# A change to a kernel

A Trainium2 kernel in raw Bass. Each change is traced through the code before it is run; then its result is given, and at the end why.

## The inputs

From the reference program:

~~~python
D_MODEL = 1024
BATCH = 1
SEQ = 2048
DEPTH = 1
DEC_BATCH = 8
DEC_SEQ = 8
PAST_LEN = 16384
PAGE_SIZE = 128
N_MIXERS = 2
SSM_WIDTH = D_MODEL // 2
SSM_GROUP = 16
SSM_GROUPS = SSM_WIDTH // SSM_GROUP
SSM_STATE = 64
SGU_WIDTH = D_MODEL
SGU_HEADS = 8
SGU_HEAD_DIM = SGU_WIDTH // SGU_HEADS
CHUNK = 128
N_EXPERT_GROUPS = 4
EXPERTS_PER_GROUP = 4
N_EXPERTS = N_EXPERT_GROUPS * EXPERTS_PER_GROUP
TOP_K = 2
D_EXPERT = D_MODEL // 4
EPS = 1e-6
kernel_name = "hybrid_s5_sgu_hmoe_step"
_drawn_inputs = setup_inputs
def setup_inputs(seed: int = 0) -> dict:
    key = jax.random.key(seed)
    ks = jax.random.split(key, 32)
    f32 = jnp.float32
    n = jnp.arange(SSM_STATE, dtype=f32)
    return {
        "x_prompt": _normal(ks[0], (BATCH, SEQ, D_MODEL), 1.0),
        "x_sample": _normal(ks[1], (DEC_BATCH, DEC_SEQ, D_MODEL), 1.0),
        "state_ssm_re": _normal(ks[2], (DEC_BATCH, SSM_GROUPS, SSM_STATE), 0.1),
        "state_ssm_im": _normal(ks[3], (DEC_BATCH, SSM_GROUPS, SSM_STATE), 0.1),
        "norm_mix": 1.0 + _normal(ks[4], (DEPTH, D_MODEL), 0.05),
        "norm_ffn": 1.0 + _normal(ks[5], (DEPTH, D_MODEL), 0.05),
        "norm_final": 1.0 + _normal(ks[6], (D_MODEL,), 0.05),
        "ssm_w_in": _normal(ks[7], (D_MODEL, SSM_WIDTH), D_MODEL ** -0.5),
        "ssm_lambda_re": -0.5 + _normal(ks[8], (SSM_GROUPS, SSM_STATE), 0.01),
        "ssm_lambda_im": math.pi * n[None, :] + _normal(ks[9], (SSM_GROUPS, SSM_STATE), 0.01),
        "ssm_log_step": jax.random.uniform(ks[10], (SSM_GROUPS,), f32, math.log(1e-3), math.log(1e-1)),
        "ssm_b_re": _normal(ks[11], (SSM_GROUPS, SSM_STATE, SSM_GROUP), (2 * SSM_GROUP) ** -0.5),
        "ssm_b_im": _normal(ks[12], (SSM_GROUPS, SSM_STATE, SSM_GROUP), (2 * SSM_GROUP) ** -0.5),
        "ssm_c_re": _normal(ks[13], (SSM_GROUPS, SSM_GROUP, SSM_STATE), (2 * SSM_STATE) ** -0.5),
        "ssm_c_im": _normal(ks[14], (SSM_GROUPS, SSM_GROUP, SSM_STATE), (2 * SSM_STATE) ** -0.5),
        "ssm_d": 1.0 + _normal(ks[15], (SSM_GROUPS, SSM_GROUP), 0.1),
        "ssm_w_out": _normal(ks[16], (SSM_WIDTH, 2 * D_MODEL), SSM_WIDTH ** -0.5),
        "sgu_w_in": _normal(ks[17], (D_MODEL, 2 * SGU_WIDTH), D_MODEL ** -0.5),
        "sgu_norm_g": 1.0 + _normal(ks[18], (SGU_WIDTH,), 0.05),
        "sgu_norm_b": _normal(ks[19], (SGU_WIDTH,), 0.02),
        "sgu_w_s": _normal(ks[20], (SGU_HEADS, CHUNK, CHUNK), CHUNK ** -0.5),
        "sgu_b_s": 1.0 + _normal(ks[21], (SGU_HEADS, CHUNK), 0.1),
        "sgu_w_out": _normal(ks[22], (SGU_WIDTH, D_MODEL), SGU_WIDTH ** -0.5),
        "moe_router_group": _normal(ks[23], (DEPTH, D_MODEL, N_EXPERT_GROUPS), D_MODEL ** -0.5),
        "moe_router_expert": _normal(ks[24], (DEPTH, D_MODEL, N_EXPERTS), D_MODEL ** -0.5),
        "moe_w_gate": _normal(ks[25], (DEPTH, N_EXPERTS, D_MODEL, D_EXPERT), D_MODEL ** -0.5),
        "moe_w_up": _normal(ks[26], (DEPTH, N_EXPERTS, D_MODEL, D_EXPERT), D_MODEL ** -0.5),
        "moe_w_down": _normal(ks[27], (DEPTH, N_EXPERTS, D_EXPERT, D_MODEL), D_EXPERT ** -0.5),
    }
def setup_inputs(seed=0):
    import zlib
    import numpy as np
    out = dict(_drawn_inputs(seed))
    spreads = {}
    factors = {}
    for name, (base, spread) in spreads.items():
        noise = np.random.default_rng([zlib.crc32(name.encode()), seed]).standard_normal(out[name].shape)
        drawn = base * np.exp(spread * noise) if base else spread * noise
        out[name] = jnp.asarray(drawn.astype(out[name].dtype))
    for name, factor in factors.items():
        out[name] = (out[name] * factor).astype(out[name].dtype)
    return out
~~~

## The kernel

This version passes the check below. Parts that the changes do not touch are left out, as marked.

~~~python
from contextlib import ExitStack
import concourse.bass as bass
from concourse import mybir
F32 = mybir.dt.float32
I32 = mybir.dt.int32
U32 = mybir.dt.uint32
F32R = mybir.dt.float32r
ALU = mybir.AluOpType
ACT = mybir.ActivationFunctionType
AX = mybir.AxisListType.X
ds = bass.ds
P = 128
D = 1024
SEQ, DECB, DECS = 2048, 8, 8
L = 8
NCH = DECB + SEQ // L
NP_CH = SEQ // L
NT = NCH * L
KD = D // P
W = 512
G, GC, ST = 32, 16, 64
PR = G // 2
CB = W // P
TT = -(-NT // P)
# ... lines 25 to 27 left out
DE = 256
SLOTS = (2 * NT + NE * (P - 1)) // P
EPS = 1e-6
# ... lines 31 to 35 left out
EW = KD * 2 * DE + (DE // P) * D
CUTS, UP_CUTS = 3, 2
CW = EW // CUTS
PIECES = KD + 1
# ... lines 40 to 43 left out
COLS, REC = NE * TT, 5
TOKEN, SUM_AT, OUT_AT, CW_, ROOT = range(REC)
# ... lines 46 to 57 left out
RING = 8
AHEAD = 4
BIG = 65536.0
def hybrid_kernel(nc, x_rows, x_first, x_cols, s0, par, bc_in, d_in, gmix, gffn, gfin, w_in, w_out, w_route,
# ... lines 62 to 67 left out
    with outer:
        scope = [outer]
        def sb(name, shape, dt=F32):
            return scope[0].enter_context(nc.sbuf_tensor(name, shape, dt))
# ... lines 72 to 75 left out
        pbig = outer.enter_context(nc.psum_tensor("pbig", [P, 8, 512], F32))
        ident = sb("ident", [P, P])
# ... lines 78 to 83 left out
        recs = sb("recs", [P, SLOTS, REC])
        rr = sb("rr", [P, TT])
        gf_p = sb("gf_p", [P, KD])
        ctrl = sb("ctrl", [1, 4 * SLOTS], I32)
        power = sb("power", [P, 1])
        gst = ExitStack()
        scope[0] = gst
        wr_sb = sb("wr_sb", [P, KD, 32])
        umix = ExitStack()
        scope[0] = umix
        U = sb("U", [P, G, NCH])
# ... lines 95 to 97 left out
        E = sb("E", [P, 2, PR, L * GC])
        tabs = sb("tabs", [P, 2224])
        BC = tabs[:, 0:1024].rearrange("p (a r c) -> p a r c", a=4, c=GC)
        BB = tabs[:, 1024:1536].rearrange("p (a r c) -> p a r c", a=2, c=GC)
# ... lines 102 to 114 left out
        epsc = sb("epsc", [P, 1])
# ... lines 116 to 174 left out
        fold = sb("fold", [P, 32])
# ... lines 176 to 202 left out
        WL = sb("WL", [P, 2 * EW], F32R)
        est = ExitStack()
        scope[0] = est
        xg = [sb(f"xg{r}", [P, D]) for r in range(RING)]
        xgH = [sb(f"xgH{b}", [P, KD, P], F32R) for b in range(2)]
        xgL = [sb(f"xgL{b}", [P, KD, P], F32R) for b in range(2)]
        sl = sb("sl", [P, DE])
        hh = [sb(f"hh{b}", [P, DE]) for b in range(2)]
        hTH = [sb(f"hTH{b}", [P, 2, P], F32R) for b in range(2)]
        hTL = [sb(f"hTL{b}", [P, 2, P], F32R) for b in range(2)]
        fo = [sb(f"fo{r}", [P, D]) for r in range(4)]
# ... lines 214 to 233 stand in the diff
        def early(t, n=2):
            return isinstance(t, int) and t < n
        def used(eng, t):
            return eng.value_load(ctrl[0:1, ds(C_AT + t, 1)], min_val=0, max_val=EW) != SKIP
        def unused(eng, t):
            return eng.value_load(ctrl[0:1, ds(C_AT + t, 1)], min_val=0, max_val=EW) == SKIP
# ... lines 240 to 251 left out
        def _(sp):
# ... lines 253 to 268 left out
            sp.dma_start(PAR[:, :, :], par).then_inc(S["par_in"], 16)
            sp.dma_start(gm_sb[:, :], gmix).then_inc(S["gm_in"], 16)
# ... lines 271 to 274 left out
            for dst_, src in ((BC[:, :, :, :], bc_in), (s0_sb[:, :, :, :], s0), (d_sb[:, :], d_in)):
                sp.dma_start(dst_, src).then_inc(S["bc_in"], 16)
# ... lines 277 to 279 left out
            sp.dma_start(gf_p[:, :], gffn).then_inc(S["rt_in"], 16)
            sp.dma_start(wr_sb[:, :, :], w_route).then_inc(S["rt_in"], 16)
# ... lines 282 to 298 left out
            sp.dma_start(w2[:, :, :], w_out).then_inc(S["wout_in"], 16)
            sp.wait_ge(S["sq_done"], TA)
            sp.dma_start(gl_b, gfin.partition_broadcast(P)).then_inc(S["gl_in"], 16)
# ... lines 302 to 333 left out
            def c_load(t):
                b, rows = t % 2, rows_of(t)
                if t >= 2:
                    sp.wait_ge(S["x2_done"], t - 1)
                sp.dma_start(cut(xr[b], rows)[:, :], x_rows[t * P:t * P + rows, :]).then_inc(S[f"xr_in{b}"], 16)
            def c_store(t):
                b, rows = t % 2, rows_of(t)
                sp.wait_ge(S["x2_done"], t + 1)
# ... lines 342 to 349 left out
            sp.wait_ge(S["w2_lo"], CB)
            sp.wait_ge(S["w2_hi"], CB)
# ... lines 352 to 364 left out
            for e in range(1, NE):
                for c in range(CUTS):
                    src = w_gu[e][:, c * CW:(c + 1) * CW] if c < UP_CUTS else w_dn[e]
                    sp.wait_ge(S["lo_split"], PIECES * (e - 1) + END[c])
                    sp.dma_start(WR[:, c * CW:(c + 1) * CW], src).then_inc(S[f"wts{c}"], 16)
        @block.gpsimd
        def _(pool):
            ch = Chain(pool, S["pool_chain"])
            ch(pool.memset(ident[:, :], 0.0))
# ... lines 374 to 380 stand in the diff
                                  pattern=[[1, P]], channel_multiplier=-1))
            pool.wait_ge(S["bc_in"], 48)
            for n in range(G // 8):
                p = slice(2 * n * GC, (2 * n + 1) * GC)
                pool.tensor_tensor(kd[p, :, :], ident[p, 2 * n * GC:(2 * n + 1) * GC].unsqueeze(1).to_broadcast([GC, 8, GC]),
# ... lines 386 to 445 left out
            pool.wait_ge(S["rl_evac"], TT)
            pool.wait_ge(S["st_stored"], 16)
            pool.wait_ge(S["dchc"], NC * TT)
# ... lines 449 to 452 left out
            def fetch(t):
                if t == 1:
                    pool.wait_ge(S["tab_ready"], 16)
                    pool.wait_ge(S["ctl_done"], 1)
                col = pool.value_load(ctrl[0:1, C_COL + t:C_COL + t + 1], min_val=0, max_val=REC * (COLS - 1)) if t else 0
                pool.tensor_copy(recs[:, t, :], tab[:, :, :].rearrange("p c w -> p (c w)")[:, ds(col, REC)]).then_inc(S["rec_set"], 1)
                pool.wait_ge(S["rec_set"], t + 1)
            def gather(t):
                r, q = t % RING, t % 4
# ... lines 462 to 465 left out
                if t >= RING:
                    pool.wait_ge(S["fo_done_e"], t - RING + 1)
                    pool.wait_ge(S[f"as{q}"], 16 * (t // 4) - 16)
                pool.indirect_dma_start(xg[r][:, :], None, x2D,
# ... lines 470 to 473 left out
            def sum_gather(t):
                pool.wait_ge(S["xgt_done"], 2 * t + 2)
                pool.wait_ge(S[f"as{t % 4}"], 16 * (t // 4))
                pool.indirect_dma_start(xg[t % RING][:, :], None, sumD,
                                        bass.IndirectOffsetOnAxis(ap=recs_u[:, t, OUT_AT:OUT_AT + 1], axis=0),
                                        bounds_check=NT - 1, oob_is_err=False).then_inc(S[f"ag{t % 4}"], 16)
            def sum_scatter(t):
# ... lines 481 to 486 stand in the diff
                    pool.wait_ge(S["fo_done_e"], t - 1)
                b = t % 2
# ... lines 489 to 498 stand in the diff
                if s >= 2:
                    sum_scatter(s - 2)
                if s >= 3:
                    out_scatter(s - 3)
                gather(s + AHEAD)
# ... lines 504 to 522 stand in the diff
                else:
                    with pool.If(unused(pool, s + AHEAD)):
                        drain(s, s + AHEAD)
                    with pool.Else():
                        step(s)
                        rest(s + 1)
            for t in range(AHEAD):
                gather(t)
# ... lines 531 to 536 stand in the diff
            act.activation(sm[:, 0, :], PAR[:, 2, :], ACT.Exp).then_inc(S["act_small"], 1)
            act.wait_ge(S["dch"], 2)
            act.activation(sm[:, 3, :], sm[:, 1, :], ACT.Exp).then_inc(S["act_small"], 1)
            act.activation(sm[:, 4, :], sm[:, 1, :], ACT.Exp, scale=float(L)).then_inc(S["act_small"], 1)
            def x_hi(t):
# ... lines 542 to 546 left out
            def x_root(t):
# ... lines 548 to 551 left out
                act.activation(xrow[b][0:rows, :], xrow[b][0:rows, :], ACT.Square, accum_out=asq[0:rows, t:t + 1]).then_inc(S["sq_done"], 1)
                act.wait_ge(S["sq_done"], t + 1)
                act.activation(rin[0:rows, t:t + 1], asq[0:rows, t:t + 1], ACT.Sqrt, scale=1.0 / D, bias=epsc[0:rows, :]).then_inc(S["std_done"], 1)
            def w1_hi(k):
                act.wait_ge(S[f"win{k}"], 16)
                act.activation(w1H[:, k, :], w1[:, k, :], ACT.Copy, scale=gm_sb[:, k:k + 1]).then_inc(S["w1_hi"], 1)
            def spread(q):
                act.wait_ge(S["tr_done"], q + 1)
                bank = pbig[:, 4 + q % 4, :]
                if q == 0:
                    act.wait_ge(S["w1_lo"], KD)
# ... lines 563 to 567 left out
            def x_scale(t):
# ... lines 569 to 575 left out
                act.activation(us[0:rows, :, L - 1 - j, :], pbig[0:rows, t % 4, :].rearrange("p (g c) -> p g c", c=GC), ACT.Copy,
                               scale=rin[0:rows, t:t + 1]).then_inc(S["us_done"], 1)
# ... lines 578 to 587 left out
            act.wait_ge(S["gm_in"], 16)
            x_hi(0)
            w1_hi(0)
            w1_hi(1)
            act.wait_ge(S["c_g1"], 1)
            act.activation(AN[:, 3, :, :], AN[:, 1, :, :], ACT.Sin).then_inc(S["act_small"], 1)
# ... lines 594 to 600 stand in the diff
                    x_hi(t + 1)
                x_root(t)
                if t == 7:
                    spread(0)
                if t in (L + 2, L + 3):
# ... lines 606 to 625 left out
            def w2_hi(n):
                act.activation(w2H[n][:, :, :], w2[:, :, n * 512:(n + 1) * 512], ACT.Copy).then_inc(S["w2_hi"], 1)
            def c_y_hi(t, part):
# ... lines 629 to 635 left out
                if t >= 2 and part == 0:
                    act.wait_ge(S["a_done"], 4 * t - 4)
                if part == 0:
                    act.activation(ysH[b][:, 0:CB - 1, 0:rows], yflat[:, 0:CB - 1, t * P:t * P + rows], ACT.Copy).then_inc(S["ys_hi"], 1)
                else:
                    act.activation(ysH[b][:, CB - 1, 0:rows], ylast[:, t * P:t * P + rows], ACT.Copy).then_inc(S["ys_hi"], 1)
            def b_head(r):
                act.activation(Sc[r % SB][:, :, 0:DECB], s0_sb[:, :, r, :], ACT.Copy).then_inc(S["sp_head"], 1)
            def cl_turned(h):
                r = slice(8 * h, 8 * h + 8)
                act.activation(CLn[:, r, :], CL[:, 0, r, GC:(L + 1) * GC], ACT.Copy, scale=-1.0).then_inc(S["cl_neg"], 1)
# ... lines 647 to 665 left out
            act.wait_ge(S["wout_in"], 16)
# ... lines 667 to 676 left out
            def c_gate(t):
                rows = P if t < TF else LAST
                if t >= 1:
                    act.wait_ge(S["x2_done"], t)
                    act.wait_ge(S["ssq_done"], t)
                for n in range(2):
                    act.wait_ge(S["a_done"], 4 * t + 1 + n)
                    act.activation(sg[0:rows, n * 512:(n + 1) * 512], pbig[0:rows, 2 + n, :], ACT.Sigmoid).then_inc(S["sig_done"], 1)
# ... lines 685 to 700 left out
            def c_routed(t):
# ... lines 702 to 704 left out
                act.activation(logit[0:rows, t, :], pbig[0:rows, 6, 256:276], ACT.Copy,
                               scale=rr[0:rows, t:t + 1]).then_inc(S["rl_evac"], 1)
# ... lines 707 to 712 left out
            def cut_hi(to, c):
                if c < UP_CUTS:
                    for k in range(4 * c, 4 * c + 4):
                        act.activation(WH[:, ds(to + k * 2 * DE, 2 * DE)], WR[:, k * 2 * DE:(k + 1) * 2 * DE], ACT.Copy,
                                       scale=gf_p[:, k:k + 1]).then_inc(S["hi_split"], 1)
                else:
                    act.activation(WH[:, ds(to + c * CW, CW)], WR[:, c * CW:(c + 1) * CW], ACT.Copy).then_inc(S["hi_split"], 1)
# ... lines 720 to 742 left out
            act.wait_ge(S["ctl_done"], 1)
# ... lines 744 to 749 left out
            def e_silu(s, b):
                act.wait_ge(S["gu_done"], s + 1)
                if not early(s, 1):
                    act.wait_ge(S["h_done"], s)
                else:
                    act.wait_ge(S["rec_set"], 1)
                act.activation(sl[:, :], pbig[:, 6, 0:DE], ACT.Silu, scale=recs[:, s, ROOT:ROOT + 1]).then_inc(S["sl_done"], 1)
            def e_ht_hi(s, b):
                act.wait_ge(S["ht_done"], s + 1)
                if not early(s):
                    act.wait_ge(S["dn_done"], s)
                act.activation(hTH[b][:, :, :], pbig[:, 7, 0:2 * P].rearrange("p (a m) -> p a m", a=2), ACT.Copy).then_inc(S["ht_hi"], 1)
            def e_square(s, b, r):
                act.wait_ge(S["dn_evac"], s + 1)
                if not early(s, 1):
                    act.wait_ge(S["acc_sq"], s)
                if not early(s):
                    act.wait_ge(S["root_set"], s - 1)
                act.activation(pbig[:, 2:4, :], xg[r][:, :].rearrange("p (a m) -> p a m", a=2), ACT.Square,
                               accum_out=ess[:, b:b + 1]).then_inc(S["acc_sq"], 1)
            def e_words(s):
                return (act.value_load(ctrl[0:1, ds(C_NEXT + s, 1)], min_val=0, max_val=EW),
                        act.value_load(ctrl[0:1, ds(C_EXP + s, 1)], min_val=0, max_val=NE - 1))
            def e_cut(s, to, e, cs):
                with act.If(to != SKIP):
                    for c in cs:
                        act.wait_ge(S[f"wts{c}"], e * 16 + 32)
                        if not early(s, 1):
                            act.wait_ge(S["gu_done"] if c < UP_CUTS else S["dn_done"], s if c < UP_CUTS else s + 1)
                        act.wait_ge(S["ctl_done"], 1)
                        cut_hi(to, c)
            def e_act(s, r, before):
                b, now = r % 2, e_words(s)
                e_silu(s, b)
                e_x(s + 1, 1 - b)
                if not early(s):
                    e_square(s - 2, b, (r - 2) % RING)
                e_ht_hi(s, b)
                if before is not None:
# ... lines 789 to 809 stand in the diff
                        e_cut(s - 1, *before, (2,))
                        e_cut(s, *now, (0, 1))
                        e_rest(s + 1, now)
                    with act.Else():
                        e_last(s, before)
                    act.nop()
            e_x(0, 0)
            now = None
            for s in range(FULL - 1):
                now = e_act(s, s % RING, now)
            e_rest(FULL - 1, now)
        @block.tensor
        def _(pe):
            def a_tile(t):
# ... lines 824 to 828 left out
                for k in range(KD):
# ... lines 830 to 834 left out
                    mm = pe.matmul(out, xL[b][:, k, 0:rows], w1H[:, k, :], start=False, stop=(k == KD - 1))
                mm.then_inc(S["um_done"], 1)
            def a_spread(q):
# ... lines 838 to 846 left out
                if q == 0:
                    pe.wait_ge(S["us8_in"], 16 * L)
                    for g in range(G):
                        mm = pe.transpose(bank[:, g * DECB:(g + 1) * DECB], us8[:, g, :, :].rearrange("p j c -> p (j c)"), ident[0:DECB, 0:DECB])
                else:
# ... lines 852 to 854 left out
                    for n in range(4):
                        g = 4 * f + n
                        mm = pe.transpose(bank[:, n * P:(n + 1) * P], us[:, g, :, :].rearrange("p j c -> p (j c)"), ident[:, :])
                mm.then_inc(S["tr_done"], 1)
            def k_groups():
                pe.wait_ge(S["cl_ready"], 1)
                pe.wait_ge(S["ue_act"], 9)
                for q in range(4):
                    for a in range(2):
                        for n in range(G // 8):
                            for h in range(2):
                                r = 4 * n + q
                                mm = pe.matmul(pbig[2 * n * GC:(2 * n + 1) * GC, 6 + h, q * P:(q + 1) * P], BB[h * ST:(h + 1) * ST, a, r, :],
                                               CL[h * ST:(h + 1) * ST, a, r, 0:L * GC], start=(a == 0), stop=(a == 1))
                mm.then_inc(S["k_done"], 1)
            def e_spread(f):
# ... lines 871 to 874 left out
                    pe.wait_ge(S["k_evac"], G // 4)
                if f >= 4:
                    pe.wait_ge(S["et_evac"], f - 3)
                bank = pbig[:, 4 + f % 4, :]
                for a in range(2):
# ... lines 880 to 886 stand in the diff
                    a_spread(0)
                if t in (L + 1, L + 2):
                    for q in range(4 * (t - L) - 3, 4 * (t - L) + 1):
                        a_spread(q)
                if t == K_AT:
# ... lines 892 to 895 left out
            def b_state(r):
# ... lines 897 to 906 left out
                for a in range(2):
                    for g in range(2):
                        h = g * ST
                        mm = pe.matmul(pbig[h:h + ST, 2 * b + a, 0:NCH], E[:, a, r, h:h + ST], U[:, 2 * r + g, :], start=True, stop=True)
                mm.then_inc(S["v_done"], 1)
            def b_out(r):
# ... lines 913 to 927 left out
                def part(table, states, last):
                    for g in range(2):
                        h = slice(g * ST, (g + 1) * ST)
                        mm = pe.matmul(outs[g], table[h, :], states[h, 0:NCH], start=False, stop=last)
                        if last:
                            mm.then_inc(S["y_done"], 1)
# ... lines 934 to 952 left out
            def c_proj(t, ns, ks=range(CB)):
                b, rows = t % 2, P if t < TF else LAST
                for n in ns:
                    if n == 2 or t == 0:
                        pe.wait_ge(S["ys_lo"], 2 * t + 1)
                    if t == 0:
                        pe.wait_ge(S["w2_lo"], (2, 3, 0, 1).index(n) + 1)
                    else:
                        pe.wait_ge(S["sig_done" if n >= 2 else "x2_done"], 2 * t - 3 + n if n >= 2 else t)
                    for k in ks:
                        if k == CB - 1:
                            pe.wait_ge(S["ys_lo"], 2 * t + 2)
                        pe.matmul(pbig[0:rows, n, :], ysH[b][:, k, 0:rows], w2H[n][:, k, :], start=(k == 0), stop=False)
                        pe.matmul(pbig[0:rows, n, :], ysH[b][:, k, 0:rows], w2L[n][:, k, :], start=False, stop=False)
                        mm = pe.matmul(pbig[0:rows, n, :], ysL[b][:, k, 0:rows], w2H[n][:, k, :], start=False, stop=(k == CB - 1))
                    if k == CB - 1:
                        mm.then_inc(S["a_done"], 1)
            def c_turn(t):
                b, rows = t % 2, P if t < TF else LAST
                pe.wait_ge(S["x2_done"], t + 1)
                for n in range(2):
                    if t >= 1:
                        pe.wait_ge(S["xt_evac"], 2 * t - 1 + n)
                    for k in range(4):
                        mm = pe.transpose(pbig[:, 4 + n, k * P:k * P + rows], x2[b][0:rows, (4 * n + k) * P:(4 * n + k + 1) * P],
                                          ident[0:rows, 0:rows])
                    mm.then_inc(S["xt_done"], 1)
            def c_logit(t):
                rows = P if t < TF else LAST
                pe.wait_ge(S["xt_evac"], 2 * t + 2)
                if t >= 1:
                    pe.wait_ge(S["rl_evac"], t)
                for k in range(KD):
                    c = 32 * (k % 4)
                    mm = pe.matmul(pbig[c:c + 32, 6, 0:rows], wr_sb[:, k, :], xnT[:, k, 0:rows], start=(k < 4), stop=(k >= 4))
                mm.then_inc(S["lt_done"], 1)
# ... lines 989 to 995 stand in the diff
                pe.wait_ge(S["d_ready"], n + 1)
                if n >= 1:
                    pe.wait_ge(S["pos_read"], n)
                out = pbig[:, 7, 0:(hi - lo) * NE]
                pe.matmul(out, upper[:, :], EE[:, lo:hi, :].rearrange("p t e -> p (t e)"), start=True, stop=False)
                pe.matmul(out, ones[:, :], EP[:, lo:hi, :].rearrange("p t e -> p (t e)"), start=False, stop=True).then_inc(S["pos_done"], 1)
            for t in range(TT):
# ... lines 1003 to 1005 left out
                    pe.wait_ge(S["gelu_done"], G)
                    continue
                c_proj(t, (2, 3))
                if t >= 1:
# ... lines 1010 to 1016 stand in the diff
                    positions(2)
                c_proj(t, (1,))
                if t >= 1:
                    c_fold(t - 1)
# ... lines 1021 to 1029 left out
            for c in range(4):
                mm = pe.matmul(pbig[0:1, 1, c * SLOTS:(c + 1) * SLOTS], words_f[:, c:c + 1], ident[:, 0:SLOTS], start=True, stop=True)
            mm.then_inc(S["words_done"], 1)
            pe.wait_ge(S["ctl_done"], 1)
            pe.nop().then_inc(S["dn_done"], 1)
            def e_turn(s, r):
                pe.wait_ge(S[f"gat{r % 4}"], 4 * (s - r % 4) + 16)
                for n in range(2):
                    if not early(s, 1):
                        pe.wait_ge(S["xgt_evac"], 2 * s - 1 + n)
                        pe.wait_ge(S["xgt_lo"], 2 * s - 1 + n)
                    for k in range(4):
                        mm = pe.transpose(pbig[:, 4 + n, k * P:(k + 1) * P], xg[r][:, (4 * n + k) * P:(4 * n + k + 1) * P], ident[:, :])
                    mm.then_inc(S["xgt_done"], 1)
            def e_up(s, b, off, e):
                pe.wait_ge(S["xgt_evac"], 2 * s + 2)
                if not early(s, 1):
                    pe.wait_ge(S["h_done"], s)
                pe.wait_ge(S["lo_split"], e * PIECES + KD)
                pe.wait_ge(S["ctl_done"], 1)
                for k in range(KD):
                    w = ds(off + k * 2 * DE, 2 * DE)
                    pe.matmul(pbig[:, 6, :], xgH[b][:, k, :], WH[:, w], start=(k == 0), stop=False)
                    pe.matmul(pbig[:, 6, :], xgH[b][:, k, :], WL[:, w], start=False, stop=False)
                pe.wait_ge(S["xgt_lo"], 2 * s + 2)
                for k in range(KD):
                    mm = pe.matmul(pbig[:, 6, :], xgL[b][:, k, :], WH[:, ds(off + k * 2 * DE, 2 * DE)], start=False, stop=(k == KD - 1))
                mm.then_inc(S["gu_done"], 1)
            def e_hturn(s, b):
                pe.wait_ge(S["h_done"], s + 1)
                if not early(s, 1):
                    pe.wait_ge(S["ht_evac"], s)
# ... lines 1062 to 1080 stand in the diff
            def e_step(s, r, before):
                now, b = words(s), r % 2
                if before:
                    e_hturn(s - 1, 1 - b)
                e_up(s, b, *now)
                e_turn(s + 1, (r + 1) % RING)
                if before:
                    e_down(s - 1, 1 - b, *before)
# ... lines 1089 to 1105 stand in the diff
                    with pe.Else():
                        e_last(s, now, before)
                    pe.nop()
            e_turn(0, 0)
            now = None
            for s in range(FULL - 1):
                now = e_step(s, s % RING, now)
            e_rest(FULL - 1, now)
        @block.vector
        def _(dve):
            ch = Chain(dve, S["dch"])
            tt, ts, stt = dve.tensor_tensor, dve.tensor_scalar, dve.scalar_tensor_tensor
            dve.wait_ge(S["par_in"], 16)
            lr, li = PAR[:, 0, :], PAR[:, 1, :]
            dve.wait_ge(S["act_small"], 1)
# ... lines 1121 to 1124 left out
            for l in range(9):
                n = ts(AN[:, 0, l, :], ang, float(L << (l - 1)) if l else 1.0, None, ALU.mult)
            ch(n)
            n_ = rh
            ch(ts(n_, x_, INV_2PI, ROUND, ALU.mult, ALU.add))
# ... lines 1130 to 1134 left out
            ts(rh, r_, 0.5, None, ALU.mult).then_inc(S["c_g1"], 1)
            def w1_lo(k):
                dve.wait_ge(S["w1_hi"], k + 1)
                stt(w1L[:, k, :], w1[:, k, :], gm_sb[:, k:k + 1], w1H[:, k, :].bitcast(F32), ALU.mult, ALU.subtract).then_inc(S["w1_lo"], 1)
# ... lines 1139 to 1162 left out
            dve.wait_ge(S["act_small"], 5)
# ... lines 1164 to 1329 left out
            def c_y_lo(t, part):
                b, rows = t % 2, P if t < TF else LAST
                dve.wait_ge(S["ys_hi"], 2 * t + part + 1)
# ... lines 1333 to 1336 left out
                tt(ysL[b][:, k, 0:rows], y, ysH[b][:, k, 0:rows].bitcast(F32), ALU.subtract).then_inc(S["ys_lo"], 1)
            def w2_lo(n):
                m = (2, 3, 0, 1).index(n)
                dve.wait_ge(S["w2_hi"], m + 1)
                tt(w2L[n][:, :, :], w2[:, :, n * 512:(n + 1) * 512], w2H[n][:, :, :].bitcast(F32), ALU.subtract).then_inc(S["w2_lo"], 1)
            dve.wait_ge(S["turned_on"], 2 * PR)
            dve.wait_ge(S["fo_done"], 2 * PR)
            w2_lo(2)
            c_y_lo(0, 0)
            dve.wait_ge(S["fo_raw"], PR)
            tt(FO[:, :, :, 0:DECB], FO[:, :, :, 0:DECB], F0[:, :, :, :], ALU.add).then_inc(S["fo_sum"], 1)
            dve.wait_ge(S["fo_sum"], 1)
            w2_lo(3)
            w2_lo(0)
            w2_lo(1)
# ... lines 1352 to 1361 stand in the diff
                def lk(ins):
                    at[0] += 1
                    ins.then_inc(S["dchc"], 1)
                    dve.wait_ge(S["dchc"], NC * t + at[0])
                dve.wait_ge(S[f"xr_in{b}"], 8 * (t - b) + 16)
                if t >= 2:
                    dve.wait_ge(S[f"x2_st{b}"], 16 * (t - b))
                    dve.wait_ge(S["xt_done"], 2 * t - 2)
                dve.wait_ge(S["sig_done"], 2 * t + 2)
                dve.wait_ge(S["a_done"], 4 * t + 4)
# ... lines 1372 to 1374 left out
                dve.nop().then_inc(S["x2_done"], 1)
                dve.wait_ge(S["ssq_done"], t + 1)
                mean, y_, h_, t2 = nv[0:rows, 0:1], nv[0:rows, 1:2], nv[0:rows, 2:3], nv[0:rows, 3:4]
                lk(ts(mean, ssq[0:rows, t:t + 1], 1.0 / D, EPS, ALU.mult, ALU.add))
                lk(ts(nvi[0:rows, 0:1], mean.bitcast(I32), 1, None, ALU.logical_shift_right))
                lk(ts(nvi[0:rows, 1:2], nvi[0:rows, 0:1], -1.0, RSQRT_SEED, ALU.mult, ALU.add))
                lk(ts(h_, mean, -0.5, None, ALU.mult))
                yy = nvi[0:rows, 1:2].bitcast(F32)
                for k in range(3):
                    lk(stt(t2, yy, h_, yy, ALU.mult, ALU.mult))
                    lk(stt(y_ if k < 2 else rr[0:rows, t:t + 1], t2, 1.5, yy, ALU.add, ALU.mult))
# ... lines 1386 to 1392 left out
            def route_a(n):
# ... lines 1394 to 1396 left out
                dve.wait_ge(S["rl_evac"], hi)
# ... lines 1398 to 1528 left out
            dve.nop().then_inc(S["ctl_done"], 1)
            dve.wait_ge(S["st_stored"], 16)
            dve.wait_ge(S["rl_evac"], TT)
# ... lines 1532 to 1538 left out
            def e_h(s, b):
                dve.wait_ge(S["sl_done"], s + 1)
                if not early(s):
                    dve.wait_ge(S["ht_done"], s - 1)
                stt(hh[b][:, :], pbig[:, 6, DE:2 * DE], recs[:, s, ROOT:ROOT + 1], sl[:, :], ALU.mult, ALU.mult).then_inc(S["h_done"], 1)
            def e_ht(s, b):
                dve.wait_ge(S["ht_hi"], s + 1)
                if not early(s):
                    dve.wait_ge(S["dn_done"], s)
                ht = pbig[:, 7, 0:2 * P].rearrange("p (a m) -> p a m", a=2)
                tt(hTL[b][:, :, :], ht, hTH[b][:, :, :].bitcast(F32), ALU.subtract).then_inc(S["ht_evac"], 1)
            def e_norm(s, b, r):
                q = r % 4
                dve.wait_ge(S["root_set"], s + 1)
                if early(s, 1):
                    dve.wait_ge(S["gl_in"], 16)
                if not early(s, 4):
                    dve.wait_ge(S[f"os{q}"], 4 * (s - q))
                stt(fo[q][:, :], xg[r][:, :], eroot[:, b:b + 1], gl_b, ALU.mult, ALU.mult).then_inc(S["fo_done_e"], 1)
            def e_sum(s, r):
                q = r % 4
                dve.wait_ge(S["dn_done"], s + 2)
                if not early(s, 4):
                    dve.wait_ge(S[f"ag{q}"], 4 * (s - q))
                rows = xg[r][:, :].rearrange("p (a m) -> p a m", a=2)
                stt(rows, pbig[:, 0:2, :], recs[:, s, CW_:CW_ + 1], rows, ALU.mult, ALU.add).then_inc(S["dn_evac"], 1)
            def e_words(s):
                return (dve.value_load(ctrl[0:1, ds(C_NEXT + s, 1)], min_val=0, max_val=EW),
                        dve.value_load(ctrl[0:1, ds(C_EXP + s, 1)], min_val=0, max_val=NE - 1))
            def e_cut(s, to, e, cs):
                with dve.If(to != SKIP):
                    dve.wait_ge(S["ctl_done"], 1)
                    for c in cs:
                        cut_lo(to, e + 1, c)
            for k in range(PIECES):
# ... lines 1574 to 1577 left out
            def e_step(s, r, before):
                b, now = r % 2, e_words(s)
                e_h(s, b)
                e_x_lo(s + 1, 1 - b)
                if not early(s, 1):
                    e_sum(s - 1, (r - 1) % RING)
                e_ht(s, b)
                if not early(s):
                    e_norm(s - 2, b, (r - 2) % RING)
                if before is not None:
# ... lines 1588 to 1610 stand in the diff
                        e_norm(s - 2, b, (s - 2) % RING)
                        e_cut(s - 1, *before, (2,))
                        e_cut(s, *now, (0, 1))
                        e_rest(s + 1, now)
                    with dve.Else():
                        e_last(s, before)
                    dve.nop()
            now = None
            for s in range(FULL - 1):
                now = e_step(s, s % RING, now)
            e_rest(FULL - 1, now)
# ... lines 1622 to 1677 left out
~~~

## The check

Each version is built for the chip and then run in the instruction-level simulator with its race detector on. The run must end, and the outputs must be finite and agree with the reference within bounds. A version can fail by a data race, a semaphore race, a deadlock, NaN or inf, wrong values, a read of memory that it has not written, or a refusal by the build. The simulator fills memory that was never written with NaN and refuses most reads of bytes that still belong to an earlier tile.

## Change 1, to the kernel above

~~~diff
--- before.py
+++ after.py
@@ -214,20 +214,22 @@
         ess = sb("ess", [P, 2])
         emean = sb("emean", [P, 2])
         eroot = sb("eroot", [P, 2])
+        ess_half = sb("ess_half", [P, 2])
+        mean_half = sb("mean_half", [P, 1])
         gap = sb("gap", [P, GAP])
         WH = sb("WH", [P, 2 * EW], F32R)
         WR = sb("WR", [P, EW])
         est.close()
         wst.close()
-        names = """par_in gm_in bc_in win0 win1 win2 win3 win4 win5 win6 win7 rt_in gl_in dch act_small c_g1 c_pool eps_set ld_done
+        names = """par_in gm_in bc_in win0 win1 win2 win3 win4 win5 win6 win7 rt_in gl_in dch act_small c_g1 c_pool
             x_in0 x_in1 xrow_in0 xrow_in1 w1_hi w1_lo xh_done xl_done sq_done std_done rin_done um_done us_done us8_in tr_done ue_act ue_dve
             kd_ready f0_ready ph_ready pws_ready pool_chain cl_ready e_ready wt_small tabs_ready k_done k_evac k_full et_done et_evac
             t_zero t_in0 t_in1 t_in2 t_in3 v_done rot_done z_done scan_done turned_on sp_zero sp_head cl_neg fo_done y_done gelu_done
             y_stored yt_st0 yt_st1 yt_st2 yt_st3 y_in y_tail fo_raw fo_sum st_stored
-            wout_in w2_hi w2_lo ys_hi ys_lo a_done sig_done x2_done xr_in0 xr_in1 x2_st0 x2_st1 wr_scaled rr_zero xt_done xt_evac lt_done lt_evac fold_set rl_done rl_evac ssq_done dchc
+            wout_in w2_hi w2_lo ys_hi ys_lo a_done sig_done x2_done xr_in0 xr_in1 x2_st0 x2_st1 route_set xt_done xt_evac lt_done lt_evac  rl_done rl_evac ssq_done dchc
             dchd exp_d consts tab_set tab_clear d_ready pos_done pos_read idx_done tab_in tab_first tab_ready tot_done words_set words_done ctl_done exp_in rec_set
             gat0 gat1 gat2 gat3 xgt_done xgt_evac xgt_lo gu_done h_done sl_done ht_done ht_evac hi_split lo_split dn_done dn_evac wts0 wts1 wts2
-ag0 ag1 ag2 ag3 as0 as1 as2 as3 os0 os1 os2 os3 acc_sq mean_set root_set fo_done_e ht_hi""".split()
+ag0 ag1 ag2 ag3 as0 as1 as2 as3 os0 os1 os2 os3 os_end dn_half half_sum half_sq acc_sq mean_set root_set fo_done_e ht_hi""".split()
         S = {n: sem(n) for n in names}
         block = outer.enter_context(nc.Block())
         NC = 12
@@ -374,7 +376,7 @@
             ch(pool.affine_select(out=ident[:, :], in_=ident[:, :], compare_op=ALU.not_equal, fill=1.0, base=0,
                                   pattern=[[-1, P]], channel_multiplier=1))
             ch(pool.memset(power[:, :], -0.5))
-            pool.memset(epsc[:, :], EPS).then_inc(S["eps_set"], 1)
+            pool.memset(epsc[:, :], EPS).then_inc(S["c_pool"], 1)
             pool.memset(ones[:, :], 1.0).then_inc(S["c_pool"], 1)
             ch(pool.memset(upper[:, :], 1.0))
             ch(pool.affine_select(out=upper[:, :], in_=upper[:, :], compare_op=ALU.is_gt, fill=0.0, base=0,
@@ -481,6 +483,15 @@
                 pool.wait_ge(S["dn_evac"], t + 1)
                 pool.indirect_dma_start(sumD, bass.IndirectOffsetOnAxis(ap=recs_u[:, t, SUM_AT:SUM_AT + 1], axis=0), xg[t % RING][:, :], None,
                                         bounds_check=NT - 1, oob_is_err=False).then_inc(S[f"as{t % 4}"], 16)
+            def root_last(t):
+                b = t % 2
+                pool.wait_ge(S["half_sq"], 1)
+                ch(pool.tensor_scalar(mean_half[:, :], ess_half[:, 0:1], 1.0 / D, EPS, ALU.mult, ALU.add))
+                pool.wait_ge(S["half_sq"], 2)
+                pool.wait_ge(S["fo_done_e"], t - 1)
+                pool.tensor_tensor(emean[:, b:b + 1], mean_half[:, :], ess_half[:, 1:2], ALU.add).then_inc(S["mean_set"], 1)
+                pool.wait_ge(S["mean_set"], t + 1)
+                pool.tensor_tensor(eroot[:, b:b + 1], emean[:, b:b + 1], power[:, :], ALU.pow).then_inc(S["root_set"], 1)
             def root(t):
                 pool.wait_ge(S["acc_sq"], t + 1)
                 if t >= 2:
@@ -489,10 +500,10 @@
                 pool.tensor_scalar(emean[:, b:b + 1], ess[:, b:b + 1], 1.0 / D, EPS, ALU.mult, ALU.add).then_inc(S["mean_set"], 1)
                 pool.wait_ge(S["mean_set"], t + 1)
                 pool.tensor_tensor(eroot[:, b:b + 1], emean[:, b:b + 1], power[:, :], ALU.pow).then_inc(S["root_set"], 1)
-            def out_scatter(t):
+            def out_scatter(t, done=None):
                 pool.wait_ge(S["fo_done_e"], t + 1)
                 pool.indirect_dma_start(y_out, bass.IndirectOffsetOnAxis(ap=recs_u[:, t, OUT_AT:OUT_AT + 1], axis=0), fo[t % 4][:, :], None,
-                                        bounds_check=NT - 1, oob_is_err=False).then_inc(S[f"os{t % 4}"], 16)
+                                        bounds_check=NT - 1, oob_is_err=False).then_inc(S[done or f"os{t % 4}"], 16)
             def step(s):
                 if s >= 4:
                     sum_gather(s)
@@ -504,19 +515,19 @@
                 if s >= 2:
                     root(s - 2)
             def drain(s, n):
-                for k in range(s, n + 3):
-                    if k < n:
-                        sum_gather(k)
+                for k in range(s, n):
+                    sum_gather(k)
                     if k - 2 < n - 4:
                         sum_scatter(k - 2)
-                    if k == n + 1:
-                        root(k - 2)
-                    if k - 3 < n:
-                        out_scatter(k - 3)
-                    if k - 2 < n - 1:
-                        root(k - 2)
-                for t in range(n - 4, n):
+                    out_scatter(k - 3, "os_end" if k - 3 >= n - 4 else None)
+                    root(k - 2)
+                for t in range(n - 8, n - 4):
                     pool.wait_ge(S[f"os{t % 4}"], 16 * (t // 4 + 1))
+                root(n - 2)
+                out_scatter(n - 3, "os_end")
+                root_last(n - 1)
+                out_scatter(n - 2, "os_end")
+                out_scatter(n - 1, "os_end")
             def rest(s):
                 if s + AHEAD == SLOTS:
                     drain(s, SLOTS)
@@ -531,6 +542,7 @@
             for s in range(FULL - AHEAD):
                 step(s)
             rest(FULL - AHEAD)
+            pool.wait_ge(S["os_end"], 16 * 4)
         @block.scalar
         def _(act):
             act.wait_ge(S["par_in"], 16)
@@ -594,7 +606,7 @@
             act.activation(AN[:, 4, :, :], AN[:, 2, :, :], ACT.Sin).then_inc(S["act_small"], 1)
             for k in range(2, KD):
                 w1_hi(k)
-            act.wait_ge(S["eps_set"], 1)
+            act.wait_ge(S["c_pool"], 2)
             x_hi(1)
             for t in range(TA):
                 if 1 <= t < TA - 1:
@@ -789,21 +801,28 @@
                     e_cut(s - 1, *before, (2,))
                 e_cut(s, *now, (0, 1))
                 return now
+            def e_square_half(s, r, n):
+                act.wait_ge(S["half_sum"], n + 1)
+                act.activation(pbig[:, 2 + n, :], xg[r][:, n * 512:(n + 1) * 512], ACT.Square, scale=1.0 if n == 0 else 2.0 ** -5,
+                               accum_out=ess_half[:, n:n + 1]).then_inc(S["half_sq"], 1)
             def e_last(s, before):
                 b = s % 2
+                e_silu(s, b)
+                e_cut(s - 1, *before, (2,))
                 e_square(s - 2, b, (s - 2) % RING)
                 e_ht_hi(s, b)
-                e_cut(s - 1, *before, (2,))
                 e_square(s - 1, 1 - b, (s - 1) % RING)
-                e_square(s, b, s % RING)
+                act.wait_ge(S["acc_sq"], s)
+                for n in range(2):
+                    e_square_half(s, s % RING, n)
             def e_rest(s, before):
                 b = s % 2
                 now = e_words(s)
-                e_silu(s, b)
                 if s + 1 == SLOTS:
                     e_last(s, before)
                 else:
                     with act.If(used(act, s + 1)):
+                        e_silu(s, b)
                         e_x(s + 1, 1 - b)
                         e_square(s - 2, b, (s - 2) % RING)
                         e_ht_hi(s, b)
@@ -880,7 +899,7 @@
                     for r in range(2):
                         mm = pe.transpose(bank[:, (2 * a + r) * P:(2 * a + r + 1) * P], E[:, a, 2 * f + r, :], ident[:, :])
                 mm.then_inc(S["et_done"], 1)
-            pe.wait_ge(S["c_pool"], 1)
+            pe.wait_ge(S["c_pool"], 2)
             for t in range(TA):
                 a_tile(t)
                 if t == 6:
@@ -989,7 +1008,7 @@
             def c_fold(t):
                 rows = P if t < TF else LAST
                 pe.wait_ge(S["lt_evac"], t + 1)
-                pe.wait_ge(S["fold_set"], 1)
+                pe.wait_ge(S["route_set"], KD + 1)
                 pe.matmul(pbig[0:rows, 6, 256:288], lt[:, 0:rows], fold[:, :], start=True, stop=True).then_inc(S["rl_done"], 1)
             def positions(n):
                 lo, hi = BATCHES[n]
@@ -1010,7 +1029,7 @@
                     c_turn(t - 1)
                 c_proj(t, (0,))
                 if t == 1:
-                    pe.wait_ge(S["wr_scaled"], KD)
+                    pe.wait_ge(S["route_set"], KD)
                 if t >= 1:
                     c_logit(t - 1)
                 if t == TF:
@@ -1062,19 +1081,32 @@
                 for k in range(2):
                     mm = pe.transpose(pbig[:, 7, k * P:(k + 1) * P], hh[b][:, k * P:(k + 1) * P], ident[:, :])
                 mm.then_inc(S["ht_done"], 1)
+            def down_half(n, out, b, off):
+                for k in range(2):
+                    w = ds(off + (KD * 2 * DE + k * D + n * 512), 512)
+                    pe.matmul(out, hTH[b][:, k, :], WH[:, w], start=(k == 0), stop=False)
+                    pe.matmul(out, hTH[b][:, k, :], WL[:, w], start=False, stop=False)
+                    mm = pe.matmul(out, hTL[b][:, k, :], WH[:, w], start=False, stop=(k == 1))
+                return mm
+            def e_down_n(s, b, off, e, n):
+                if n == 0:
+                    pe.wait_ge(S["ht_evac"], s + 1)
+                    if not early(s, 1):
+                        pe.wait_ge(S["dn_evac"], s)
+                    pe.wait_ge(S["lo_split"], e * PIECES + PIECES)
+                    pe.wait_ge(S["ctl_done"], 1)
+                mm = down_half(n, pbig[:, n, :], b, off)
+                if n == 1:
+                    mm.then_inc(S["dn_done"], 1)
             def e_down(s, b, off, e):
+                for n in range(2):
+                    e_down_n(s, b, off, e, n)
+            def e_down_last(s, b, off, e):
                 pe.wait_ge(S["ht_evac"], s + 1)
-                if not early(s, 1):
-                    pe.wait_ge(S["dn_evac"], s)
                 pe.wait_ge(S["lo_split"], e * PIECES + PIECES)
                 pe.wait_ge(S["ctl_done"], 1)
                 for n in range(2):
-                    for k in range(2):
-                        w = ds(off + (KD * 2 * DE + k * D + n * 512), 512)
-                        pe.matmul(pbig[:, n, :], hTH[b][:, k, :], WH[:, w], start=(k == 0), stop=False)
-                        pe.matmul(pbig[:, n, :], hTH[b][:, k, :], WL[:, w], start=False, stop=False)
-                        mm = pe.matmul(pbig[:, n, :], hTL[b][:, k, :], WH[:, w], start=False, stop=(k == 1))
-                mm.then_inc(S["dn_done"], 1)
+                    down_half(n, pbig[:, 4 + n, :], b, off).then_inc(S["dn_half"], 1)
             def words(s):
                 return (pe.value_load(ctrl[0:1, ds(C_AT + s, 1)], min_val=0, max_val=EW),
                         pe.value_load(ctrl[0:1, ds(C_EXP + s, 1)], min_val=0, max_val=NE - 1))
@@ -1089,17 +1121,20 @@
                 return now
             def e_last(s, now, before):
                 b = s % 2
-                e_down(s - 1, 1 - b, *before)
+                e_hturn(s - 1, 1 - b)
+                e_up(s, b, *now)
+                e_down_n(s - 1, 1 - b, *before, 0)
                 e_hturn(s, b)
-                e_down(s, b, *now)
+                e_down_n(s - 1, 1 - b, *before, 1)
+                e_down_last(s, b, *now)
             def e_rest(s, before):
                 now, b = words(s), s % 2
-                e_hturn(s - 1, 1 - b)
-                e_up(s, b, *now)
                 if s + 1 == SLOTS:
                     e_last(s, now, before)
                 else:
                     with pe.If(used(pe, s + 1)):
+                        e_hturn(s - 1, 1 - b)
+                        e_up(s, b, *now)
                         e_turn(s + 1, (s + 1) % RING)
                         e_down(s - 1, 1 - b, *before)
                         e_rest(s + 1, now)
@@ -1352,10 +1387,10 @@
             dve.wait_ge(S["rt_in"], 32)
             dve.wait_ge(S["y_done"], G)
             for k in range(KD):
-                ts(wr_sb[:, k, :], wr_sb[:, k, :], gf_p[:, k:k + 1], None, ALU.mult).then_inc(S["wr_scaled"], 1)
-            dve.tensor_reduce(fold[:, :], ident[:, :].rearrange("p (n c) -> p c n", c=32), AX, ALU.add).then_inc(S["fold_set"], 1)
-            dve.memset(rr[:, :], 0.0).then_inc(S["rr_zero"], 1)
-            dve.wait_ge(S["rr_zero"], 1)
+                ts(wr_sb[:, k, :], wr_sb[:, k, :], gf_p[:, k:k + 1], None, ALU.mult).then_inc(S["route_set"], 1)
+            dve.tensor_reduce(fold[:, :], ident[:, :].rearrange("p (n c) -> p c n", c=32), AX, ALU.add).then_inc(S["route_set"], 1)
+            dve.memset(rr[:, :], 0.0).then_inc(S["route_set"], 1)
+            dve.wait_ge(S["route_set"], KD + 2)
             def c_mix(t):
                 b, rows = t % 2, P if t < TF else LAST
                 at = [0]
@@ -1588,23 +1623,32 @@
                     e_cut(s - 1, *before, (2,))
                 e_cut(s, *now, (0, 1))
                 return now
+            def e_sum_last(s, r):
+                q = r % 4
+                dve.wait_ge(S[f"ag{q}"], 4 * (s - q))
+                for n in range(2):
+                    dve.wait_ge(S["dn_half"], n + 1)
+                    row = xg[r][:, n * 512:(n + 1) * 512]
+                    stt(row, pbig[:, 4 + n, :], recs[:, s, CW_:CW_ + 1], row, ALU.mult, ALU.add).then_inc(S["half_sum"], 1)
             def e_last(s, before):
                 b = s % 2
+                e_h(s, b)
+                e_cut(s - 1, *before, (2,))
+                e_ht(s, b)
                 e_sum(s - 1, (s - 1) % RING)
-                e_ht(s, b)
-                e_cut(s - 1, *before, (2,))
                 e_norm(s - 2, b, (s - 2) % RING)
-                e_sum(s, s % RING)
+                e_sum_last(s, s % RING)
                 e_norm(s - 1, 1 - b, (s - 1) % RING)
+                dve.wait_ge(S["half_sum"], 2)
                 e_norm(s, b, s % RING)
             def e_rest(s, before):
                 b = s % 2
                 now = e_words(s)
-                e_h(s, b)
                 if s + 1 == SLOTS:
                     e_last(s, before)
                 else:
                     with dve.If(used(dve, s + 1)):
+                        e_h(s, b)
                         e_x_lo(s + 1, 1 - b)
                         e_sum(s - 1, (s - 1) % RING)
                         e_ht(s, b)
~~~

### Trace

1. The hunks in order.
 - Allocation and names: adds `ess_half` [P,2] and `mean_half` [P,1]. `eps_set` folds into `c_pool`, and `wr_scaled`, `fold_set` and `rr_zero` fold into `route_set`. Adds `os_end`, `dn_half`, `half_sum`, `half_sq`.
 - Pool: the eps memset increments `c_pool`. Adds `root_last`, gives `out_scatter` a `done` name, rewrites `drain`, and adds a final wait on `os_end`.
 - ACT: waits `c_pool` at 2. Adds `e_square_half`, reorders `e_last`, and moves `e_silu` into the branches.
 - PE: waits on `c_pool` and `route_set`. Adds `down_half`, `e_down_n`, `e_down_last`. `e_last` writes banks 4 and 5.
 - DVE: `route_set` increments. Adds `e_sum_last` and a new `e_last`, and moves `e_h` into the branches.

2. Do the folded semaphores still order their data? `c_pool` gets two Pool increments, eps then ones. The printed waits, in ACT and in PE, ask for 2, so both writes are complete. `route_set` gets eight from the `wr_sb` scaling, one from `fold`, one from `rr`, all on DVE, whose queue the Trainium skill (PSUM page) calls strict FIFO. `KD` = 8 covers the weights, `KD + 1` = 9 covers `fold`, and `KD + 2` = 10 covers `rr`. No second engine adds to either in the printed lines; any other `c_pool` use lies in lines left out.

3. The final PE work, s = n-1. `e_hturn(s - 1)` and `e_up(s)` come first, then half 0 of down(s-1), `e_hturn(s)`, half 1, then `e_down_last`.
 - Are banks 4 and 5 free? They held the transposes of slot s. `e_up` waits `xgt_evac` and `xgt_lo` at `2 * s + 2`, so both readers are done.
 - Bank 7: `e_hturn(s)` waits `ht_evac` at s, after ACT and DVE have read slot s-1.
 - `down_half` opens each bank with `start=(k == 0)`, one group per bank, so no other group's bits are cleared.
 - `dn_done` is not raised for slot s. Its readers for the last slot were `e_sum(s)`, now replaced by waits on `dn_half`.

4. The final DVE and ACT work. `e_sum_last` waits `ag{q}` at `4 * (s - q)` and `dn_half` at 1, then 2. DVE reads bank 4 while PE may write bank 5, which are different banks. ACT squares half n after `half_sum` n+1 into bank `2 + n`, which only ACT uses here. `act.wait_ge(S["acc_sq"], s)` follows the square of slot s-1.
 The scale is right: (x · 2^-5)² = x²/1024 = x²/D, so the second accumulator needs no division and the first gets `1.0 / D` and `EPS` on Pool. `e_norm(s)` waits `half_sum` 2 and `root_set` s+1.
 Moving `e_silu` and `e_h` into both sides of the branch keeps one execution per slot.

5. The wait cycle among engines: ACT's `e_cut(s - 1, ..., (2,))` waits `dn_done` at s, which is the initial nop plus slots 0 to s-2. PE has issued those before the last slot. `e_ht_hi(s)` needs `ht_done` s+1; PE reaches that after half 0 of down(s-1), which needs `ht_evac` s from the previous slot and `lo_split`. DVE's cut of piece 2 precedes `e_ht(s)`, and ACT's precedes `e_ht_hi(s)`, so the weight pieces arrive before PE needs them. No cycle is seen here.

6. `drain(s, n)` with n = s+4. The trips k = s to s+3 gather s to s+3, sum-scatter s-2 and s-1, out-scatter s-3 to s, and take roots s-2 to s+1. The out-scatter of s (= n-4) goes to `os_end`, and so do n-3, n-2 and n-1: four, 64 in all, matching `16 * 4`. `e_norm` of slots n-4 to n-1 needs out-scatters n-8 to n-5, which keep the `os{q}` names. The sum 64 can only be met by all four DMAs, so sharing one semaphore is harmless. This closes.

7. `root_last` contains `ch(pool.tensor_scalar(mean_half[:, :], ess_half[:, 0:1], ...))`. `ch` is `Chain(pool, S["pool_chain"])`. Which value does it wait for? The class body is left out. Its uses fix much of its shape: `ch(pool.memset(ident...))` is followed by an `affine_select` on the same bytes, so each call must increment and wait, with no slot argument. ACT's `act.wait_ge(S["dch"], 2)` reads DVE's `Chain` semaphore as a running total. A target that grows by one per call must be counted in Python while the program is built.

8. How many times is that call built? `rest(s)` builds `drain(s, s + AHEAD)` under `pool.If(unused(...))`, then `step(s)` and `rest(s + 1)` under `Else`, down to `drain(s, SLOTS)`. So `root_last` is built once per nesting level, while only one of these drains runs.
 With the count at N before the first, the drains wait for N+1, N+2, N+3 and so on. At run time `pool_chain` stands at N when the chosen drain is reached, and its one instruction raises it to N+1.

9. Could the first drain be the chosen one? NT = 264·8 = 2112, so there are 4224 token places, exactly 33 blocks of 128. With 16 experts (4 groups of 4), SLOTS = (4224 + 16·127)//128 = 48. Each expert rounds its count up to a whole block, so the used slots exceed 33 unless every expert's count is a multiple of 128. The average waste is about half a block per expert, so some 41 slots is the ordinary figure.
 `FULL` is left out. The loops treat it as the slots that are always used, and 33 is the guaranteed minimum. With 33, `rest(29)` tests slot 33 first and a drain about eight levels down runs, waiting near N+9 against an actual N+1.

10. Is there another increment that could fill the gap? The skipped drains are in branches not taken, and `step` and `root` use `mean_set` and `rec_set` with slot-derived targets and increment `root_set`, not `ch`. Those explicit slot counts in the neighbouring code are independent of the number of builds; the new call is the one that is not. Pool therefore stops in `root_last` before writing `emean`. `root_set` never reaches n, DVE stays in `e_norm(s)`, and `os_end` stays at 32 because the last two out-scatters follow.

11. New operands: Pool touches only SBUF (`ess_half`, `mean_half`, `emean`), and ACT writes `ess_half` before each read through `half_sq` 1 and 2. The eight Q7 cores each keep their own partitions, so no core crossing arises. The growth is 12 bytes of data per partition.

12. Weighing: the half-row pipeline closes in banks, values and DMA counts. The fault is the build-time chain count inside a branch built several times but executed once, met by Pool in any drain but the first. It does not depend on timing. The residual doubt is the unprinted body of `Chain`. The forecast is a run that never ends.

Verdict before the run: it deadlocks (chance of passing: 13 in 100).

### Result

The version deadlocked.

~~~text
DeadlockException: Deadlock detected!
simulate(): machine quiescent with 5 timeline(s) still parked — deadlock:
  Core 0: PL waits for an instruction of its own.
  The program has branches, so an instruction said to be still to come may never run.
  Core 0: PL is stuck at I-3041 (EventSemaphore, just before kernel.py:492): pool_chain (Sem138) is 45 and must be >= 52. PL I-3184 (TensorScalarPtr, kernel.py:489) would add 1, but comes 74 instructions after this wait, on the same engine; 7 more instructions would add to it.
  Core 0: DVE is stuck at I-35325 (EventSemaphore, just before kernel.py:1592): root_set (Sem250) is 39 and must be >= 40. PL I-3044 (TensorTensor, kernel.py:494) would add 1, but comes 2 instructions after I-3041, where PL is stuck; 56 more instructions would add to it.
  Core 0: SP is stuck at I-35677 (EventSemaphore, just after kernel.py:371): barrier_Pool_Activation_PE_DVE_SP_release (Sem97) is 0 and must be >= 1. PL I-35680 (EventSemaphore) would add 4, but comes 607 instructions after I-3041, where PL is stuck.
  Core 0: ACT is stuck at I-35671 (EventSemaphore): barrier_Pool_Activation_PE_DVE_SP_release (Sem97) is 0 and must be >= 1. PL I-35680 (EventSemaphore) would add 4, but comes 607 instructions after I-3041, where PL is stuck.
  Core 0: PE is stuck at I-35673 (EventSemaphore): barrier_Pool_Activation_PE_DVE_SP_release (Sem97) is 0 and must be >= 1. PL I-35680 (EventSemaphore) would add 4, but comes 607 instructions after I-3041, where PL is stuck.
~~~

## Trying a fix

Step 8 found it. `pool_chain` is 45 after the chosen drain's own increment, so N is 44; the wait for 52 is N+8, the eighth copy of `root_last`. DVE's `root_set` 39 against 40 follows. The intermediate can take a count derived from `t`; no other printed branch has such a call.

~~~diff
--- before.py
+++ after.py
@@ -487,9 +487,10 @@
                 b = t % 2
                 pool.wait_ge(S["half_sq"], 1)
-                ch(pool.tensor_scalar(mean_half[:, :], ess_half[:, 0:1], 1.0 / D, EPS, ALU.mult, ALU.add))
+                pool.tensor_scalar(mean_half[:, :], ess_half[:, 0:1], 1.0 / D, EPS, ALU.mult, ALU.add).then_inc(S["mean_set"], 1)
+                pool.wait_ge(S["mean_set"], t + 1)
                 pool.wait_ge(S["half_sq"], 2)
                 pool.wait_ge(S["fo_done_e"], t - 1)
                 pool.tensor_tensor(emean[:, b:b + 1], mean_half[:, :], ess_half[:, 1:2], ALU.add).then_inc(S["mean_set"], 1)
-                pool.wait_ge(S["mean_set"], t + 1)
+                pool.wait_ge(S["mean_set"], t + 2)
                 pool.tensor_tensor(eroot[:, b:b + 1], emean[:, b:b + 1], power[:, :], ALU.pow).then_inc(S["root_set"], 1)
             def root(t):
~~~

Slots 0 to t-1 leave `mean_set` at t, so the two writes raise it to t+1 and t+2 in whichever drain runs. Both same-engine reads stay guarded, and `root_last` is its last printed user. The new risk is an unprinted use of that semaphore. A fault hidden in the final scatters or in the shifted allocation is possible, but the counts in steps 3 to 6 recount correctly. Chance of passing: 88 in 100.

The patched version passed the check.

The pass confirms that the slot-derived `mean_set` targets end the hang and that no second fault shows in the check; the patched version was not run on a chip. The patch cures the fault: `mean_half` is still written before it is read, with no more order than `ch` asked for, and it gives up no part of the change. That 45 includes the copy's own increment rests on the left-out body of `Chain`. The printed lines show no other place to mend.

## Why change 1 failed

A wait built once per alternative branch needs a target that the increments on the executed path reach. The rule comes from the count itself: Python advances it for every built copy, while the engine adds only for the copy that runs.

Before the change the drain took every root through `root`, whose `mean_set` target comes from `t`, and its other calls are gathers and scatters, so no drain held a `ch` call and the number of copies did not matter.

A chip would hang too (not run): the count comes from the code, and the Trainium skill's page on debugging hangs names unsatisfiable semaphore waits as a cause.

The trace in hindsight. The forecast was right. Steps 7 and 8 decided it, and they hold: a target that grows per built call, in a body built once per level and run once.

Step 9's "near N+9" was an estimate from some 41 slots; the run used 40, giving N+8.

Step 7 inferred the left-out body of `Chain`, and step 9 guessed `FULL` = 33; the message's counts fit both. ACT and PE reaching the closing barrier bears out step 5 as to their waits. Steps 3, 4 and 6 name no second fault, and the patched version keeps what they trace and passes.

To carry over. When a counted chaining helper is called inside a body that Python builds several times under alternative runtime branches, compare its target in each copy with the increments that actually execute on that path; a target derived from the slot does not drift where every path makes the increments up to that slot.
